# A change to a kernel

A Trainium2 kernel in raw Bass. Each change is traced through the code before it is run; then its result is given, and at the end why.

## The inputs

From the reference program:

~~~python
D_MODEL = 1024
BATCH = 1
SEQ = 1024
DEPTH = 1
POOL_WINDOWS = (2, 4, 8, 16)
POOL_GROUPS = len(POOL_WINDOWS)
POOL_WIDTH = D_MODEL
POOL_GROUP_DIM = POOL_WIDTH // POOL_GROUPS
SSM_EXPAND = 2
SSM_INNER = SSM_EXPAND * D_MODEL
SSM_HEAD_DIM = 64
SSM_HEADS = SSM_INNER // SSM_HEAD_DIM
SSM_GROUPS = 8
SSM_HEADS_PER_GROUP = SSM_HEADS // SSM_GROUPS
SSM_STATE = 128
SSM_CONV = 4
SSM_CHUNK = 128
SSM_CONV_DIM = SSM_INNER + 2 * SSM_GROUPS * SSM_STATE
SSM_NORM_GROUP = SSM_INNER // SSM_GROUPS
N_BRANCHES = 2
SPLITS = (
    POOL_WIDTH,
    POOL_WIDTH + SSM_INNER,
    POOL_WIDTH + SSM_INNER + SSM_CONV_DIM,
    POOL_WIDTH + SSM_INNER + SSM_CONV_DIM + SSM_HEADS,
    POOL_WIDTH + SSM_INNER + SSM_CONV_DIM + SSM_HEADS + D_MODEL,
)
IN_COLS = POOL_WIDTH + SSM_INNER + SSM_CONV_DIM + SSM_HEADS + N_BRANCHES * D_MODEL
PEER_HEADS = 8
PEER_KEYS = 128
PEER_EXPERTS = PEER_KEYS * PEER_KEYS
PEER_QUERY = 256
PEER_HALF = PEER_QUERY // 2
PEER_TOPK = 16
def setup_inputs(seed: int = 0) -> dict:
    key = jax.random.key(seed)
    ks = jax.random.split(key, 20)
    f32 = jnp.float32
    nrm = lambda k, shape, scale: jax.random.normal(k, shape, f32) * scale
    dt0 = jnp.exp(jax.random.uniform(ks[6], (DEPTH, SSM_HEADS), f32)
                  * (math.log(0.1) - math.log(0.001)) + math.log(0.001))
    return {
        "x": nrm(ks[0], (BATCH, SEQ, D_MODEL), 1.0),
        "w_in": nrm(ks[1], (DEPTH, D_MODEL, IN_COLS), D_MODEL ** -0.5),
        "pool_w": nrm(ks[2], (DEPTH, POOL_GROUPS, POOL_GROUP_DIM, POOL_GROUP_DIM), POOL_GROUP_DIM ** -0.5),
        "pool_scale": 1.0 + nrm(ks[3], (DEPTH, POOL_WIDTH), 0.02),
        "conv_w": nrm(ks[4], (DEPTH, SSM_CONV, SSM_CONV_DIM), SSM_CONV ** -0.5),
        "conv_b": nrm(ks[5], (DEPTH, SSM_CONV_DIM), 0.02),
        "dt_bias": dt0 + jnp.log(-jnp.expm1(-dt0)),
        "a_log": jnp.log(jax.random.uniform(ks[7], (DEPTH, SSM_HEADS), f32, 1.0, 16.0)),
        "d_skip": 1.0 + nrm(ks[8], (DEPTH, SSM_HEADS), 0.02),
        "ssm_norm_w": 1.0 + nrm(ks[9], (DEPTH, SSM_INNER), 0.02),
        "ssm_out": nrm(ks[10], (DEPTH, SSM_INNER, D_MODEL), SSM_INNER ** -0.5),
        "w_out": nrm(ks[11], (DEPTH, D_MODEL, D_MODEL), D_MODEL ** -0.5 * DN_BETA),
        "ln1_g": 1.0 + nrm(ks[12], (DEPTH, D_MODEL), 0.02),
        "ln1_b": nrm(ks[13], (DEPTH, D_MODEL), 0.02),
        "w_q": nrm(ks[14], (DEPTH, D_MODEL, PEER_HEADS * PEER_QUERY), D_MODEL ** -0.5),
        "sub_keys": nrm(ks[15], (DEPTH, 2, PEER_KEYS, PEER_HALF), PEER_HALF ** -0.5),
        "expert_u": nrm(ks[16], (DEPTH, PEER_EXPERTS, D_MODEL), D_MODEL ** -0.5),
        "expert_v": nrm(ks[17], (DEPTH, PEER_EXPERTS, D_MODEL), DN_BETA),
        "ln2_g": 1.0 + nrm(ks[18], (DEPTH, D_MODEL), 0.02),
        "ln2_b": nrm(ks[19], (DEPTH, D_MODEL), 0.02),
    }
def setup_inputs(seed=0):
    import zlib
    import numpy as np
    out = dict(_drawn_inputs(seed))
    spreads = {}
    factors = {'pool_scale': 3.237, 'd_skip': 3.517, 'ssm_norm_w': 2.791, 'ln2_g': 2.907, 'ln2_b': 2.842}
    for name, (base, spread) in spreads.items():
        noise = np.random.default_rng([zlib.crc32(name.encode()), seed]).standard_normal(out[name].shape)
        drawn = base * np.exp(spread * noise) if base else spread * noise
        out[name] = __import__('jax').numpy.asarray(drawn.astype(out[name].dtype))
    for name, factor in factors.items():
        out[name] = (out[name] * factor).astype(out[name].dtype)
    return out
~~~

## The kernel

This version passes the check below. Parts that the changes do not touch are left out, as marked.

~~~python
from contextlib import ExitStack
import concourse.bass as bass
from concourse import mybir
ALU = mybir.AluOpType
ACT = mybir.ActivationFunctionType
AX = mybir.AxisListType
F32 = mybir.dt.float32
I32 = mybir.dt.int32
U32 = mybir.dt.uint32
BF16 = mybir.dt.bfloat16
ds = bass.ds
P = 128
SEQ = 1024
D = 1024
KD = D // P
T = 256
NT = T // P
CHUNK = (1, 1, 2, 2, 2)
NC = len(CHUNK)
TILES = SEQ // P
FIRST = [sum(CHUNK[:c]) for c in range(NC + 1)]
WINDOWS = (2, 4, 8, 16)
HALO = 16
INNER = 2 * D
HEADS = 32
HD = 64
GROUPS = 8
HG = HEADS // GROUPS
GW = HG * HD
TAPS = 4
PH = 8
KEYS = 128
TOPK = 16
UNITS = NT * PH
CANDIDATES = ((1, 0, 0, 8), (1, 1, 0, 4), (0, 0, 2, 6), (0, 1, 2, 2),
              (1, 0, 8, 8), (1, 1, 4, 4), (0, 0, 8, 8), (0, 1, 4, 4), (1, 2, 2, 3), (0, 2, 3, 2), (1, 3, 3, 1))
FIRST_CAND = sum(n for _, _, _, n in CANDIDATES[:4])
NCAND = sum(n for _, _, _, n in CANDIDATES)
EXPERTS = KEYS * KEYS
ALPHA = 2.0 ** 0.25
EPS = 1e-5
NEG = -1e30
LOWEST = -3.4028234663852886e38
RING = 4
AJ = 4
BA, BC, BW, BD = 8 * AJ, 12, 4, 8
BLOCKS = BA + BC + BW + BD
MA, MC, MW, MD = 12, 8, 4, 8
TA, TW, TD = 12, 4, 8
ROWS = 12
DIAGS = 8
HALF = P // 2
LEAD = 28
PAIRED = 800
GROUP = 4
LEAD2 = 7
WIDE = 10
AHEAD = 5
TILE = PH * TOPK
PAIRS = TILES * TILE
WIDTHS = ((128, 28, 16, 42, 24), (40, 6, 6, 12, 12), (88, 16, 10, 34, 32), (124, 26, 16, 40, 38), (128, 28, 16, 42, 42))
EARLY = 24
BEGIN = [EARLY + sum(map(sum, WIDTHS[1:c])) - (0 if c else sum(WIDTHS[0])) for c in range(NC)]
END = EARLY + sum(map(sum, WIDTHS[1:]))
PA, PC, PW, PD = 32, 7, 16, 42
ATC = AJ * PA
ATW = ATC + 4 * PC
ATD = ATW + PW
EDGES = (0, ATC, ATW, ATD, ATD + PD, ATD + 2 * PD)
def step(c, off):
    stage = max(n for n in range(5) if EDGES[n] <= max(off, 0))
    length = EDGES[stage + 1] - EDGES[stage]
    return BEGIN[c] + sum(WIDTHS[c][:stage]) + (off - EDGES[stage]) * WIDTHS[c][stage] // length
def position(p):
    c = max(c for c in range(NC) if BEGIN[c] <= p)
    at = p - BEGIN[c]
    for stage, width in enumerate(WIDTHS[c]):
        if at < width:
            return c, EDGES[stage] + at * (EDGES[stage + 1] - EDGES[stage]) // width
        at -= width
def step_of_v(q):
    if q >= PAIRED:
        return q + LEAD2
    return min(q + LEAD, PAIRED)
DECAYS = (7, 8, 10, 11)
CONV = (0, 1, 3, 4)
FILL = 3
def made_main(c, m):
    if CHUNK[c] == NT:
        return True
    if m < AJ * MA:
        return m % MA not in DECAYS[2:]
    return not AJ * MA + MC + 2 <= m < AJ * MA + MC + 4
def made_turn(c, m):
    if m < AJ * TA:
        return not (c < FILL and m % TA in CONV or CHUNK[c] < NT and m % TA in (6, 9))
    return CHUNK[c] == NT or not AJ * TA + 2 <= m < AJ * TA + 4
def ordinals(made, n):
    table, total = [], 0
    for c in range(NC):
        table.append([])
        for m in range(n):
            table[c].append(total)
            total += made(c, m)
    return table + [[total]]
MAIN_AT = ordinals(made_main, AJ * MA + MC + MW + MD)
TURN_AT = ordinals(made_turn, AJ * TA + TW + TD)
def where(q):
    tile = q // TILE
    c = max(c for c in range(NC) if FIRST[c] <= tile)
    return c, tile - FIRST[c], q // TOPK - FIRST[c] * PH
def share_of_pe(p):
    if p >= END:
        return 0.6
    c, off = position(p)
    if off < ATC:
        return SHARES[c][0] if off % PA >= 19 else 0.0
    if off < ATW:
        return 0.0
    if off < ATD:
        return SHARES[c][1]
    return SHARES[c][2] if off < ATD + 30 else SHARES[c][3]
SHARES = ((0.0, 0.0, 0.0, 0.0), (0.3, 0.7, 1.0, 1.0), (0.3, 0.7, 1.0, 1.0), (0.8, 0.8, 1.0, 1.0), (0.8, 0.8, 1.0, 1.0))
# ... lines 124 to 149 left out
SETTLE = 6
# ... lines 151 to 163 left out
BANKED = spans_of_bank()
ON_PE, ORDER, BOTH = assign_rows()
PLACE = {(table, q): n for n, (table, q, _, _) in enumerate(ORDER)}
SCAN_ROWS, ZY_ROWS = 3, 2
GUESTS = SCAN_ROWS + ZY_ROWS
ENTER, LEAVE = 8, 4
def step_of(n):
    table, q, _, _ = ORDER[n]
    return step_of_v(q) if table else q
def guest_span(c, g):
    begin = step(c, ATW if g < SCAN_ROWS else ATD) + ENTER
    return max(begin, 0), BEGIN[c + 1] - LEAVE if c + 1 < NC else PAIRED + 1
def assign_buffers():
    used, place_of, before, entry = {}, [], [], {}
# ... lines 178 to 193 left out
BUFFER_OF, BEFORE, ENTRY, USED = assign_buffers()
def guests_done(c, by_pe, first, last):
    spans = [range(*guest_span(c, g)) for g in range(GUESTS)]
    return max([ORDER[n][3] for g in range(first, last) for n in USED[ROWS + g]
                if step_of(n) in spans[g] and ORDER[n][2] == by_pe], default=0)
PE_ORDER = [q for q in range(PAIRS) if ON_PE[q]]
PE_NUMBER = {q: n for n, q in enumerate(PE_ORDER)}
def build(nc, x, xt, wblocks, wdt, poolw, pscale, convw, convb, dtb, alog, dskip, normw,
          ln1g, ln1b, ln2g, ln2b, subkt, eu, ev, euv, out):
    with ExitStack() as ctx:
        def sb(name, shape, dt=F32):
            return ctx.enter_context(nc.sbuf_tensor(name, shape, dt))
        def pb(name):
            return ctx.enter_context(nc.psum_tensor(name, [P, 512], F32))
        def sem(name):
            return ctx.enter_context(nc.semaphore(name))
        main = pb("main0"), pb("main1")
        turn = pb("turn0"), pb("turn1")
        hbank = ctx.enter_context(nc.psum_tensor("hbank", [P, D], F32))
        ybank, stbank = hbank[:, 0:512], hbank[:, 512:1024]
# ... lines 214 to 228 left out
        ident, upper, ones = sb("ident", [P, P]), sb("upper", [P, P]), sb("ones", [P, P])
# ... lines 230 to 245 left out
        BT, CT = sb("BT", [P, 2, T]), sb("CT", [P, 2, T])
# ... lines 247 to 252 left out
        merged = sb("merged", [P, KD, T])
        state = sb("state", [P, INNER])
        lexp = sb("lexp", [P, 2, HG, P])
        gps, asb = (lexp[:, b, :, :].rearrange("p h l -> p (h l)").rearrange("p (a t) -> p a t", a=2) for b in range(2))
        pooled = asb
        mm = sb("mm", [P, 2, HG, P])
        praw = mm[:, :, :, :].rearrange("p b h l -> p (b h l)")[:, 0:2 * (HALO + T)].rearrange("p (a t) -> p a t", a=2)
        scr = sb("scr", [P, 4 * (HALO + T)])
        psa, psb = (scr[:, a * 2 * (HALO + T):(a + 1) * 2 * (HALO + T)].rearrange("p (a t) -> p a t", a=2) for a in range(2))
        xd, xdd = (scr[:, a * 2 * GW:(a + 1) * 2 * GW].rearrange("p (b n) -> p b n", b=2) for a in range(2))
        yt1, yt2 = sb("yt1", [P, GW]), sb("yt2", [P, GW])
        NTH = NT * HEADS
        dtv, dte, dtu, dtl = (yt2[:, a * NTH:(a + 1) * NTH] for a in range(4))
        dt_ = sb("dt_", [P, NTH])
        adt = sb("adt", [P, NTH])
        adtc = sb("adtc", [P, NT, 2 * HG])
        nacum, eacum, dst, cdec = (sb(n, [P, NTH]) for n in ("nacum", "eacum", "dst", "cdec"))
        rms = sb("rms", [P, 4])
        rmsr = sb("rmsr", [P, 4])
        late = sb("late", [P, INNER // P * T])
        yT = late[:, :].rearrange("p (k t) -> p k t", k=INNER // P)
        qT = late[:, 0:1024].rearrange("p (b s t) -> p b s t", b=2, s=2)
        ssb = late[:, 1024:2048].rearrange("p (b r n) -> p b r n", b=2, r=4)
        picked = late[:, 2048:2048 + TOPK * NCAND]
        snext = late[:, 3608:3608 + 2 * KEYS].rearrange("p (s n) -> p s n", s=2)
# ... lines 278 to 306 left out
        BOTHS = len(both)
# ... lines 308 to 321 left out
        main_free = sem("main_free")
        w_made = sem("w_made")
        turn_ready = sem("turn_ready")
        turn_free = sem("turn_free")
        conv_raw = sem("conv_raw")
        conv_first, conv_sum, conv_out = sem("conv_first"), sem("conv_sum"), sem("conv_out")
        pool_raw, pool_done = sem("pool_raw"), sem("pool_done")
        dt_proj, dt_abs, dt_exp, dt_u, dt_ln = (sem(n) for n in ("dt_proj", "dt_abs", "dt_exp", "dt_u", "dt_ln"))
        adt_ready, acum_ready, dec_in, dec_ready = (sem(n) for n in ("adt_ready", "acum_ready", "dec_in", "dec_ready"))
        adtc_ready = sem("adtc_ready")
        l_ready = sem("l_ready")
        m_done = sem("m_done")
        h_banked = sem("h_banked")
        y_ready, y_free, st_ready, st_used = sem("y_ready"), sem("y_free"), sem("st_ready"), sem("st_used")
        ddiag_ready, gated = sem("ddiag_ready"), sem("gated")
        rms_sqrt, rms_rstd = sem("rms_sqrt"), sem("rms_rstd")
        yn_ready = sem("yn_ready")
        pair_merged = sem("pair_merged")
        ln1_var, ln1_std, h_ready = sem("ln1_var"), sem("ln1_std"), sem("h_ready")
# ... lines 341 to 350 left out
        BANKS = 2
        TURNED = 10
        STATE = 1
        NCONST = 10
        def spread(ap, n):
            s = list(ap.shape)
            return ap.unsqueeze(len(s)).to_broadcast(s + [n])
        def heads(table, t, j, gg):
            return table[:, ds(t * HEADS + j * 2 * HG + gg * HG, HG)]
        def weave(slots, front, per_slot=1, after=0, rest=True):
            for n, _ in enumerate(slots):
                if n >= after:
                    for _ in range(per_slot):
                        next(front, None)
            if rest:
                for _ in front:
                    pass
        def mains(c, m):
            return MAIN_AT[c + m // len(MAIN_AT[0])][m % len(MAIN_AT[0])]
        def turns(c, m):
            return TURN_AT[c + m // len(TURN_AT[0])][m % len(TURN_AT[0])]
        def scans(c, j, s):
            return 2 * AJ * FIRST[c] + 2 * CHUNK[c] * j + s
        def emptied(eng, c, m):
            eng.wait_ge(main_free, mains(c, m) + BANKS)
        def unturned(eng, c, m):
            eng.wait_ge(turn_free, turns(c, m) + BANKS)
        def conv_tile(n):
            return (xs[:, 0:2, :], xs[:, 2:4, :], BT, CT)[n]
        def place(c, x):
            return lambda off: step(c, x + off)
        def row(table, q):
            if q >= PAIRED:
                n = q - PAIRED
                return both[n % BOTHS][:, table * D:(table + 1) * D], both_ready[n % BOTHS], (n // BOTHS + 1) * 16
            r, turns_ = BUFFER_OF[PLACE[table, q]]
            return rows[r], row_ready[r], (turns_ + 1) * 16
        def number(table, q):
            if q >= PAIRED:
                return BOTH[q - PAIRED][2]
            return ORDER[PLACE[table, q]][3]
        def groups_before(q):
            return q // TOPK if q < PAIRED else PAIRED // TOPK + (q - PAIRED) // GROUP
        def rows_of_pe(q):
            return sum(ON_PE[:q])
        block = ctx.enter_context(nc.Block())
        @block.sync
        def _(sp):
            def load_blocks(c, b):
                for r in range(RING):
                    sp.wait_ge(block_done, c * BLOCKS + b + r + 1)
                    sp.dma_start(ring[r][:, :, :], wblocks[ds(b + r, 1), :, :].rearrange("o p (k n) -> (o p) k n", k=KD)
                                 ).then_inc(w_ready[r], 16)
                    if c == 0 and b == 0 and r == 1:
                        load_constants()
            def load_constants():
                for dst_, src in ((wdt_s[:, :, :], wdt), (dtb_s[:, :], dtb.to_broadcast([P, HEADS])),
                                  (a_s[:, :], alog.to_broadcast([P, HEADS])), (cw[:, :, :], convw),
                                  (cbias[:, :], convb), (psc[:, :], pscale), (nw[:, :], normw),
                                  (dsk[:, :], dskip), (subk[:, :, :], subkt),
                                  (lng2[:, :], ln2g.to_broadcast([P, D]))):
                    sp.dma_start(dst_, src).then_inc(const_dma, 16)
            def load_xt(c):
                sp.dma_start(xT[:, :, 0:CHUNK[c] * P], xt[:, :, ds(FIRST[c] * P, CHUNK[c] * P)]).then_inc(xt_ready, 16)
            def superchunk(c):
                for j in range(AJ):
# ... lines 417 to 426 left out
                sp.wait_ge(turn_ready, turns(c, AJ * TA) + TURNED)
                sp.dma_start(xres[:, 0:CHUNK[c], :], x[ds(FIRST[c] * P, CHUNK[c] * P), :].rearrange("(t p) d -> p t d", p=P)).then_inc(xres_ready, 16)
                sp.dma_start(lng1, ln1g.to_broadcast([P, D])).then_inc(xres_ready, 16)
                sp.dma_start(lnb1, ln1b.to_broadcast([P, D])).then_inc(xres_ready, 16)
                for m in range(2):
                    load_blocks(c, BA + 8 + m * 4)
                sp.wait_ge(block_done, c * BLOCKS + BA + BC + RING)
            def rest(c):
                for m in range(2):
                    load_blocks(c, BA + 16 + m * 4)
# ... lines 437 to 444 left out
        def _(pool):
            pool.memset(ones[:, :], 1.0).then_inc(const_made, 1)
            pool.memset(mask[:, :], 0.0).then_inc(const_made, 1)
            pool.wait_ge(const_dma, 16 * NCONST)
            pool.memset(ident[:, :], 0.0).then_inc(const_made, 1)
            pool.wait_ge(const_made, 3)
            pool.affine_select(out=ident[:, :], in_=ident[:, :], compare_op=ALU.not_equal, fill=1.0, base=0,
# ... lines 452 to 456 left out
            pool.iota(iota[:, :], pattern=[[EXPERTS, NCAND]], base=0, channel_multiplier=0,
                      allow_small_or_imprecise_dtypes=True).then_inc(const_made, 1)
            for w in range(4):
                pool.iota(pfix[:, w, :], pattern=[[1, 16]], base=1, channel_multiplier=0,
                          allow_small_or_imprecise_dtypes=True).then_inc(const_made, 1)
            for n, (table, q, _, _) in enumerate(ORDER):
                (c, _, u), k = where(q), q % TOPK
# ... lines 464 to 478 left out
            for n, (q, _, _) in enumerate(BOTH):
                (c, _, u), k = where(q), q % TOPK
                r = n % BOTHS
                if n == 0:
                    pool.wait_ge(block_done, NC * BLOCKS + RING)
                    pool.wait_ge(idx_ready, NC * 2)
                if n == RING + 4:
                    pool.wait_ge(row_free, guests_done(NC - 1, False, SCAN_ROWS, GUESTS))
                    pool.wait_ge(row_free_pe, guests_done(NC - 1, True, SCAN_ROWS, GUESTS))
                if n == WIDE:
                    pool.wait_ge(row_free, sum(not by_pe for _, _, by_pe, _ in ORDER))
# ... lines 490 to 497 left out
        def _(pe):
            def block_in(c, turns, n):
                pe.wait_ge(w_ready[n % RING], (c * (BLOCKS // RING) + turns + n // RING + 1) * 16)
                return ring[n % RING]
            def bank(c, m, n):
                pe.wait_ge(main_free, mains(c, m + n) + 1)
                return main[mains(c, m + n) % BANKS]
            def turn_bank(c, m, n):
                pe.wait_ge(turn_free, turns(c, m + n) + 1)
                return turn[turns(c, m + n) % BANKS]
            def channels(c, dst_, w, src):
                tc = CHUNK[c] * P
                for ct in range(2):
                    for k in range(KD):
                        last = pe.matmul(dst_[:, ct * tc:(ct + 1) * tc], w[:, k, ct * P:(ct + 1) * P], src[:, k, 0:tc],
                                         start=(k == 0), stop=(k == KD - 1))
                return last
            def tokens(c, dst_, w, src):
                for t in range(CHUNK[c]):
                    for k in range(KD):
                        last = pe.matmul(dst_[:, t * 256:(t + 1) * 256], src[:, k, t * P:(t + 1) * P], w[:, k, :],
                                         start=(k == 0), stop=(k == KD - 1))
                return last
            def dt_product(c):
                pe.wait_ge(xt_ready, (c + 1) * 16)
                pe.wait_ge(st_used, scans(c, 0, 0) + STATE)
                for t in range(CHUNK[c]):
                    for k in range(KD):
                        last = pe.matmul(stbank[:, 256 + t * HEADS:256 + (t + 1) * HEADS], xT[:, k, t * P:(t + 1) * P],
                                         wdt_s[:, k, :], start=(k == 0), stop=(k == KD - 1))
                last.then_inc(dt_proj, 1)
            def dt_sums(c):
                pe.wait_ge(adt_ready, c + 1)
                nth = CHUNK[c] * HEADS
                pe.matmul(stbank[:, 320:320 + nth], upper[:, :], adt[:, 0:nth], start=True, stop=True)
                pe.matmul(stbank[:, 384:384 + nth], ones[:, :], adt[:, 0:nth], start=True, stop=True).then_inc(acum_ready, 1)
            def scan_scores(c, j, s):
                t, gg = s // 2, s % 2
                lbank = bank(c, j * MA, DECAYS[s])
                pe.matmul(lbank[:, :], ident_short[:, :], mask4, start=True, stop=False,
                          skip_group_check=True)
                for h in range(HG):
                    last = pe.matmul(lbank[:, h * P:(h + 1) * P],
                                     adtc[:, t, gg * HG + h:gg * HG + h + 1].to_broadcast([P, P]), upper[:, :],
                                     start=False, stop=(h == HG - 1), skip_group_check=True)
                last.then_inc(l_ready, 1)
            def scan_outputs(c, j, s):
                t, gg = s // 2, s % 2
                n = scans(c, j, s)
                pe.wait_ge(m_done, n + 3)
                pe.wait_ge(y_free, n + 1)
                if s >= 2:
                    pe.wait_ge(st_used, n - 1 + STATE)
                if s == 0:
                    pe.wait_ge(ddiag_ready, c * AJ + j + 1)
                pe.matmul(ybank[:, GW:2 * GW], CT[:, gg, t * P:(t + 1) * P],
                          state[:, ds(j * 2 * GW + gg * GW, GW)], start=True, stop=False, skip_group_check=True)
                for ct in range(2):
                    pe.matmul(ybank[:, ct * P:(ct + 1) * P], xs[:, 2 * gg + ct, t * P:(t + 1) * P],
                              ddiag[:, 2 * gg + ct, :], start=False, stop=False, skip_group_check=True)
                for h in range(HG):
                    last = pe.matmul(ybank[:, h * HD:(h + 1) * HD], mm[:, s % 2, h, :],
                                     xd[:, s % 2, h * HD:(h + 1) * HD], start=False, stop=(h == HG - 1),
                                     skip_group_check=True)
                last.then_inc(y_ready, 1)
                pe.wait_ge(st_used, n + STATE)
                pe.matmul(stbank[:, 0:GW], btok[:, t, gg * P:(gg + 1) * P], xdd[:, s % 2, :],
                          start=True, stop=True).then_inc(st_ready, 1)
            def convolve(c, j, n):
                pe.wait_ge(conv_raw, (c - FILL) * 4 * AJ + j * 4 + n + 1)
                dst_ = turn_bank(c, j * TA, CONV[n])
                tc = CHUNK[c] * P
                for ct in range(2):
                    for k in range(TAPS):
                        last = pe.matmul(dst_[:, ct * tc:(ct + 1) * tc], cdiag[:, ct, k, :], craw[:, n % 2, ct, k:k + tc],
                                         start=(k == 0), stop=(k == TAPS - 1))
                last.then_inc(turn_ready, 1)
# ... lines 575 to 591 left out
            def until(p):
                nonlocal at
                while at < PAIRS and step_of_v(at) < p:
                    if ON_PE[at]:
                        sum_row(at)
                    at += 1
# ... lines 598 to 616 left out
            def front_a2(c, j):
# ... lines 618 to 634 left out
                for t in range(nt):
                    for ct in range(2):
                        last = pe.transpose(dst_[:, t * 256 + ct * P:t * 256 + (ct + 1) * P],
                                            BT[:, ct, t * P:(t + 1) * P], ident[:, :])
                last.then_inc(turn_ready, 1)
                for t in range(nt):
                    dst_ = turn_bank(c, j * TA, 8 + t)
                    for gg in range(2):
                        last = pe.matmul(dst_[:, gg * P:(gg + 1) * P], BT[:, gg, t * P:(t + 1) * P],
                                         CT[:, gg, t * P:(t + 1) * P], start=True, stop=True)
                    last.then_inc(turn_ready, 1)
                pe.wait_ge(adtc_ready, c * AJ + j + 1)
                unturned(pe, c, j * TA + 8)
                scan_scores(c, j, 0)
                for s in range(2 * nt):
                    if s < 2 * nt - 1:
                        scan_scores(c, j, s + 1)
                    until(o((22, 25, 28, 30)[s]))
                    if c and j == 0 and s == 0:
                        pe.wait_ge(row_free, number(0, BEGIN[c] - 1))
                    scan_outputs(c, j, s)
# ... lines 656 to 658 left out
            def front_a3(c, j):
                until(step(c, (j + 1) * PA + 3))
                pe.wait_ge(yn_ready, c * AJ + j + 1)
                for gg in range(2):
                    dst_ = turn_bank(c, j * TA, 10 + gg)
                    for ct in range(2):
                        for t in range(CHUNK[c]):
                            last = pe.transpose(dst_[:, (ct * CHUNK[c] + t) * P:(ct * CHUNK[c] + t + 1) * P],
                                                yg[:, t, gg * GW + ct * P:gg * GW + (ct + 1) * P], ident[:, :])
                    last.then_inc(turn_ready, 1)
# ... lines 669 to 716 left out
                def query(i, hh):
                    w = block_in(c, (BA + BC + BW) // RING + i, hh)
                    dst_ = bank(c, AJ * MA + MC + MW + i * 4, hh)
                    channels(c, dst_, w, hT).then_inc(block_done, 1)
                def score(i, hh):
                    emptied(pe, c, AJ * MA + MC + MW + i * 4 + hh + 1)
                    dst_ = turn_bank(c, AJ * TA + TW + i * 4, hh)
                    for t in range(CHUNK[c]):
                        for side in range(2):
                            n = t * 2 + side
                            last = pe.matmul(dst_[:, n * KEYS:(n + 1) * KEYS], qT[:, hh % 2, side, t * P:(t + 1) * P],
                                             subk[:, side, :], start=True, stop=True)
                    last.then_inc(turn_ready, 1)
# ... lines 730 to 794 left out
        def _(act):
            def filled(c, blocks, m):
                act.wait_ge(block_done, c * BLOCKS + blocks + RING)
                return main[mains(c, m) % BANKS]
            def turned(c, m, n):
                act.wait_ge(turn_ready, turns(c, m + n) + 1 + TURNED)
                return turn[turns(c, m + n) % BANKS]
# ... lines 802 to 816 left out
            def conv_weights(c, j, n):
                if c < FILL:
                    return
                for ct in range(2):
                    for k in range(TAPS):
                        last = act.activation(cdiag[:, ct, k, :], ident[:, :], ACT.Copy,
                                              scale=cw[:, ds(j * 8 + n * 2 + ct, 1), k:k + 1].rearrange("p a b -> p (a b)"))
                last.then_inc(conv_raw, 1)
            def raw_conv(c, j, n):
# ... lines 826 to 837 left out
                if c < FILL:
                    last.then_inc(conv_first, 1)
            def front_dt(c, part):
                nth = CHUNK[c] * HEADS
                if part == 0:
                    act.wait_ge(dt_abs, c + 1)
                    act.activation(dte[:, 0:nth], dte[:, 0:nth], ACT.Exp).then_inc(dt_exp, 1)
                elif part == 1:
                    act.wait_ge(dt_u, c + 1)
                    act.activation(dtl[:, 0:nth], dtu[:, 0:nth], ACT.Ln).then_inc(dt_ln, 1)
                else:
                    act.wait_ge(dec_in, c + 1)
                    act.activation(dst[:, 0:nth], dst[:, 0:nth], ACT.Exp)
                    act.activation(eacum[:, 0:nth], stbank[:, 320:320 + nth], ACT.Exp)
                    act.activation(cdec[:, 0:nth], stbank[:, 384:384 + nth], ACT.Exp).then_inc(dec_ready, 1)
            at = 0
            def bank_h(n):
                c, first, p, _ = BANKED[n]
                of, t, _ = where(p)
                act.wait_ge(h_ready, p // TILE + 1)
                if first:
                    act.wait_ge(y_free, 2 * AJ * (FIRST[c] + CHUNK[c]) + 1)
                    act.wait_ge(st_used, 2 * AJ * (FIRST[c] + CHUNK[c]) + STATE)
                    act.drain()
                else:
                    act.wait_ge(row_free, number(0, BANKED[n - 1][3] - 1))
                for half in range(2):
                    last = act.copy(hbank[:, half * 512:(half + 1) * 512], hb[of % 2][:, t, half * 512:(half + 1) * 512])
                last.then_inc(h_banked, 1)
            def gelu(q, n):
                b, k = q // TOPK % 2, q % TOPK
                if q >= PAIRED:
                    act.wait_ge(dot_done, q + n - PAIRED)
                else:
                    act.wait_ge(row_free, number(0, q + n - 1))
                act.activation(hgel[:, b, k:k + n], hdot[:, b, k:k + n], ACT.Gelu).then_inc(gelu_ready, 1)
            def diagonal(q):
                n, g = PE_NUMBER[q], q // TOPK
                act.wait_ge(hact_ready, groups_before(q) + 1)
                if n >= DIAGS:
                    act.wait_ge(row_free_pe, n - DIAGS + 1)
                act.activation(vdiag[:, n % DIAGS, :], spots[:, :], ACT.Copy,
                               scale=hact[:, g % 2, q % TOPK:q % TOPK + 1]).then_inc(vdiag_ready, 1)
            def tile_std(t):
                act.wait_ge(ln2_var, t + 1)
                act.activation(pstd[:, :], pstd[:, :], ACT.Sqrt).then_inc(ln2_std, 1)
            def tile_out(t):
                act.wait_ge(out_ready, t + 1)
                act.dma_start(out[ds(t * P, P), :], acc[t % 2][:, :]).then_inc(out_done, 16)
            def until(p):
                nonlocal at
# ... lines 889 to 914 left out
            def front_a1(c, j):
# ... lines 916 to 920 left out
                if c and j == 0:
                    act.wait_ge(row_free, guests_done(c - 1, False, 0, GUESTS))
                    if guests_done(c - 1, True, 0, GUESTS):
                        act.wait_ge(row_free_pe, guests_done(c - 1, True, 0, GUESTS))
                act.copy(praw[:, :, HALO:HALO + tc], src).then_inc(main_free, 1)
                act.copy(praw[:, :, 0:HALO], tail)
# ... lines 927 to 929 left out
                src = filled(c, j * 8 + 2, j * MA + 1)[:, 0:2 * tc].rearrange("p (a t) -> p a t", a=2)
                act.activation(gps[:, :, 0:tc], src, ACT.Sigmoid).then_inc(main_free, 1)
                if j:
                    until(o(5))
# ... lines 934 to 946 left out
            def silu_z(c, j, g):
                nt = CHUNK[c]
                src = filled(c, j * 8 + 7 + g, j * MA + 6 + 3 * g)[:, 0:nt * GW].rearrange("p (t n) -> p t n", t=nt)
                act.activation(zs[:, 0:nt, g * GW:(g + 1) * GW], src, ACT.Silu).then_inc(main_free, 1)
            def front_a2(c, j):
                o = place(c, j * PA)
# ... lines 953 to 972 left out
                for t in range(nt):
                    act.copy(xtok[:, t, :], turned(c, j * TA, 5 + t)[:, :]).then_inc(turn_free, 1)
                act.copy(btok[:, 0:nt, :], turned(c, j * TA, 7)[:, 0:nt * 256].rearrange("p (t n) -> p t n", t=nt)
                         ).then_inc(turn_free, 1)
                until(o(20))
                for t in range(nt):
                    act.copy(cbs[:, 2 * t:2 * t + 2, :],
                             turned(c, j * TA, 8 + t)[:, 0:2 * P].rearrange("p (g l) -> p g l", g=2)).then_inc(turn_free, 1)
            def decays(c, j, s):
                n = scans(c, j, s)
                act.wait_ge(l_ready, n + 1)
                act.wait_ge(m_done, n + 1)
                t, gg = s // 2, s % 2
                lbank = main[mains(c, j * MA + DECAYS[s]) % BANKS]
                for h in range(HG):
                    last = act.activation(lexp[:, s % 2, h, :], lbank[:, h * P:(h + 1) * P], ACT.Exp,
                                          bias=nacum[:, ds(t * HEADS + j * 2 * HG + gg * HG + h, 1)])
                last.then_inc(main_free, 1)
            def front_a3(c, j):
                o = place(c, j * PA)
                steps = 2 * CHUNK[c]
                for s in range(steps):
# ... lines 995 to 999 left out
                for s in range(steps):
                    act.wait_ge(gated, scans(c, j, s) + 1)
                    act.activation(yT[:, j * 4 + s, 0:GW], yg[:, s // 2, (s % 2) * GW:(s % 2 + 1) * GW], ACT.Square,
                                   accum_out=rms[:, s:s + 1])
# ... lines 1004 to 1011 left out
            def turned_y(c, j):
                tc = CHUNK[c] * P
                for gg in range(2):
                    src = turned(c, j * TA, 10 + gg)
                    for ct in range(2):
                        k = j * 4 + gg * 2 + ct
                        last = act.activation(yT[:, ds(k, 1), 0:tc], src[:, ct * tc:(ct + 1) * tc].unsqueeze(1), ACT.Copy,
                                              scale=nw[:, ds(k, 1)])
                    last.then_inc(turn_free, 1)
# ... lines 1021 to 1051 left out
            def front_d(c):
                def query(i, hh):
                    tc = CHUNK[c] * P
                    src = filled(c, BA + BC + BW + i * 4 + hh + 1, AJ * MA + MC + MW + i * 4 + hh
                                 )[:, 0:2 * tc].rearrange("p (a t) -> p a t", a=2)
                    act.copy(qT[:, hh % 2, :, 0:tc], src).then_inc(main_free, 1)
                def score(i, hh):
                    n = 2 * CHUNK[c]
                    src = turned(c, AJ * TA + TW + i * 4, hh)[:, 0:n * KEYS].rearrange("p (a n) -> p a n", a=n)
                    act.wait_ge(topk_done, c * PH + i * 4 + hh + 1)
                    act.copy(ssb[:, hh % 2, 0:n, :], src).then_inc(turn_free, 1)
                def exps(i):
                    act.wait_ge(sm_in, c * 2 + i + 1)
                    all_ = bex[:, 0:4 * CHUNK[c], :]
                    act.activation(all_, all_, ACT.Exp).then_inc(sm_exp, 1)
# ... lines 1067 to 1110 left out
                exps(1)
            act.dma_start(lnb2[:, :], ln2b.to_broadcast([P, D])).then_inc(out_done, 16)
            act.sem_inc(main_free, BANKS)
            act.sem_inc(turn_free, BANKS)
# ... lines 1115 to 1129 left out
        def _(dve):
            def front_dt(c):
# ... lines 1132 to 1143 left out
                dve.wait_ge(dt_exp, c + 1)
                dve.tensor_scalar(u, e, 1.0, None, ALU.add).then_inc(dt_u, 1)
                dve.drain()
                dve.tensor_scalar(dt, u, -1.0, None, ALU.add)
# ... lines 1148 to 1156 left out
                dve.drain()
                dve.scalar_tensor_tensor(out=dt, in0=v, scalar=0.0, in1=l, op0=ALU.max, op1=ALU.add)
                dve.drain()
                dve.tensor_tensor(ad.rearrange("p (t h) -> p t h", t=nt), dt.rearrange("p (t h) -> p t h", t=nt),
                                  a_s[:, :].unsqueeze(1).to_broadcast([P, nt, HEADS]), ALU.mult).then_inc(adt_ready, 1)
                yield
                dve.wait_ge(acum_ready, c + 1)
                dve.tensor_scalar(na, stbank[:, 320:320 + nth], -1.0, None, ALU.mult)
                dve.drain()
                dve.tensor_tensor(de, stbank[:, 384:384 + nth], na, ALU.add).then_inc(dec_in, 1)
                yield
                dve.wait_ge(dec_ready, c + 1)
                dve.tensor_tensor(de, de, dt, ALU.mult)
                dve.drain()
            def pooling(c, j, first):
                dve.wait_ge(pool_raw, c * AJ + j + 1)
                if c and j == 0 and guests_done(c - 1, True, 0, GUESTS):
                    dve.wait_ge(row_free_pe, guests_done(c - 1, True, 0, GUESTS))
                tc = CHUNK[c] * P
                E = HALO + tc
                src, dst_, reach = praw, psa, 1
# ... lines 1178 to 1198 left out
            def convolution(c, j, n):
# ... lines 1200 to 1202 left out
                for k in range(TAPS - 1):
                    for ct in range(2):
                        w = cw[:, ds(j * 8 + n * 2 + ct, 1), k:k + 1].rearrange("p a b -> p (a b)")
                        last = dve.scalar_tensor_tensor(out=dst_[:, ct, :], in0=craw[:, n % 2, ct, k:k + tc], scalar=w,
                                                        in1=dst_[:, ct, :], op0=ALU.mult, op1=ALU.add)
                    if k < TAPS - 2:
                        dve.drain()
                last.then_inc(conv_sum, 1)
                yield
            def merge_pool(c, j):
                unturned(dve, c, j * TA + 3)
                tc = CHUNK[c] * P
                dve.tensor_tensor(merged[:, ds(j * 2, 2), 0:tc], asb[:, :, 0:tc], gps[:, :, 0:tc], ALU.mult)
                for t in range(CHUNK[c]):
                    last = dve.tensor_copy(adtc[:, t, :], adt[:, ds(t * HEADS + j * 2 * HG, 2 * HG)])
                last.then_inc(adtc_ready, 1)
                yield
            def scan_pre(c, j, s):
                t, gg = s // 2, s % 2
                n = scans(c, j, s)
                xv = xtok[:, t, gg * GW:(gg + 1) * GW].rearrange("p (h d) -> p h d", h=HG)
                dve.tensor_tensor(xd[:, s % 2, :].rearrange("p (h d) -> p h d", h=HG), xv,
                                  spread(heads(dt_, t, j, gg), HD), ALU.mult)
                dve.tensor_tensor(xdd[:, s % 2, :].rearrange("p (h d) -> p h d", h=HG), xv,
                                  spread(heads(dst, t, j, gg), HD), ALU.mult)
                yield
                emptied(dve, c, j * MA + DECAYS[s] + 1)
                dve.tensor_tensor(mm[:, s % 2, :, :], lexp[:, s % 2, :, :],
                                  cbs[:, s, :].unsqueeze(1).to_broadcast([P, HG, P]), ALU.mult).then_inc(m_done, 1)
                yield
            def scan_post(c, j, s):
# ... lines 1234 to 1243 left out
                dve.drain()
                dve.tensor_tensor(yt1[:, :], yt1[:, :], ybank[:, 0:GW], ALU.add).then_inc(y_free, 1)
                dve.wait_ge(st_ready, n + 1)
                dve.tensor_tensor(st, st, stbank[:, 0:GW], ALU.add).then_inc(st_used, 1)
                yield
                dve.drain()
                y = yg[:, t, gg * GW:(gg + 1) * GW]
                if s == 1:
                    emptied(dve, c, j * MA + 10)
                dve.tensor_tensor(y, yt1[:, :], zs[:, t, gg * GW:(gg + 1) * GW], ALU.mult).then_inc(gated, 1)
                yield
            def rms_scale(c, j):
                steps = 2 * CHUNK[c]
                yield
                dve.wait_ge(rms_sqrt, c * AJ + j + 1)
                dve.reciprocal(rmsr[:, 0:steps], rms[:, 0:steps]).then_inc(rms_rstd, 1)
                yield
            def scan(c, j):
                unturned(dve, c, j * TA + 8)
                yield from scan_pre(c, j, 0)
                steps = 2 * CHUNK[c]
                for s in range(steps):
                    if s < steps - 1:
                        yield from scan_pre(c, j, s + 1)
                    yield from scan_post(c, j, s)
                yield from rms_scale(c, j)
            def front_pair(c, q):
                tc = CHUNK[c] * P
                g, m = (a[:, q % 2, :, :].rearrange("p a b -> p (a b)")[:, 0:2 * tc].rearrange("p (a t) -> p a t", a=2)
                        for a in (lexp, mm))
                dst_ = merged[:, 2 * q:2 * q + 2, 0:tc]
                emptied(dve, c, AJ * MA + 2 * q + 2)
                dve.tensor_tensor(m, m, g, ALU.mult)
                dve.drain()
                dve.tensor_tensor(dst_, dst_, m, ALU.add).then_inc(pair_merged, 1)
                yield
            def front_w(c):
                for t in range(CHUNK[c]):
# ... lines 1282 to 1292 left out
                    dve.drain()
                    dve.tensor_scalar(lstd[:, t:t + 1], mv[:, t, 1:2], EPS, None, ALU.add).then_inc(ln1_var, 1)
                    yield
                    dve.wait_ge(ln1_std, FIRST[c] + t + 1)
# ... lines 1297 to 1328 left out
            def candidates(c):
# ... lines 1330 to 1363 left out
                dve.tensor_tensor(bex[:, 0:n_u, :], bm[:, 0:n_u, :], bm[:, 0:n_u, 0:1].to_broadcast([P, n_u, TOPK]),
                                  ALU.subtract).then_inc(sm_in, 1)
                dve.drain()
                yield
            def pick(u, units, k, n):
                shape = [P, units, 8, n]
                apart = picked[:, 0:units * 8 * n]
                at_ = posf[:, u:u + units, k:k + 8].unsqueeze(3).to_broadcast(shape)
                expert = candi[:, u:u + units, 0:n].unsqueeze(2).to_broadcast(shape)
                dve.tensor_tensor(apart.bitcast(I32).rearrange("p (u k n) -> p u k n", u=units, k=8), expert, at_, ALU.subtract)
                dve.drain()
                dve.tensor_reduce(self_[:, u:u + units, k:k + 8],
                                  apart.bitcast(U32).rearrange("p (u k n) -> p u k n", u=units, k=8), AX.X, ALU.min)
                dve.drain()
# ... lines 1378 to 1400 left out
            def front_d(c, i):
                for hh in range(4):
                    yield from side_topk(c, i, hh)
                yield from candidates(c)
                yield from choose(c, i)
# ... lines 1406 to 1418 left out
            def weights(q, n):
                g, k = divmod(q, TOPK)
                b = g % 2
                c, _, u = where(q)
                dve.wait_ge(gelu_ready, groups_before(q) + 1)
                dve.tensor_tensor(hact[:, b:b + 1, k:k + n], hgel[:, b:b + 1, k:k + n],
                                  gate[c % 2][:, ds(u, 1), k:k + n], ALU.mult).then_inc(hact_ready, 1)
            summed = weighed = 0
            def sum_row(q):
# ... lines 1428 to 1437 left out
                dve.scalar_tensor_tensor(out=a, in0=r, scalar=hact[:, g % 2, k:k + 1],
                                         in1=a, op0=ALU.mult, op1=ALU.add).then_inc(row_free, 1)
                summed = number(1, q)
            def start_tile(t):
                c, at, _ = where(t * TILE)
                h = hb[c % 2][:, at, :]
                dve.wait_ge(out_done, max(t, 1) * 16)
                dve.tensor_scalar(acc[t % 2][:, :], h, ALPHA, None, ALU.mult)
                dve.drain()
            def finish_tile(t):
# ... lines 1448 to 1461 left out
                dve.drain()
                dve.tensor_scalar(pstd[:, :], pmv[:, 1:2], EPS, None, ALU.add).then_inc(ln2_var, 1)
                yield
                yield
# ... lines 1466 to 1500 left out
            def until(p):
                nonlocal at
                for o in range(at, p):
                    pair(o)
                at = max(at, p)
            def weave(p, front, steps):
                nonlocal at
                start, done = at, 0
                for o in range(start, p):
                    pair(o)
                    while done * (p - start) < (o + 1 - start) * steps:
                        next(front, None)
                        done += 1
                at = max(at, p)
                for _ in front:
                    pass
# ... lines 1517 to 1519 left out
            dve.sem_inc(topk_done, 2)
            dve.memset(eps[:, :], EPS)
            dve.memset(ctail[:, :, :], 0.0)
            dve.memset(ptail[:, :, :], 0.0)
            dve.memset(state[:, :], 0.0)
            dve.drain()
            dve.wait_ge(const_made, 11)
            dve.tensor_copy(ident_short[:, :], ident[:, :])
            dve.tensor_tensor(spots[:, :], ident[:, 0:HALF], ident[:, HALF:P], ALU.add)
            dve.tensor_copy(mask_short[:, :], mask[:, :])
            for w in range(4):
                dve.tensor_scalar(pfix[:, w, :], pfix[:, w, :], float(WINDOWS[w]), None, ALU.min)
            dve.drain()
            dve.reciprocal(pfix[:, :, :], pfix[:, :, :])
            dve.drain()
            for w in range(4):
                dve.tensor_scalar(pfix[:, w, :], pfix[:, w, :], float(WINDOWS[w]), None, ALU.mult)
            dve.wait_ge(const_dma, 16 * NCONST)
            dve.wait_ge(a_made, 1)
# ... lines 1539 to 1576 left out
_OUT = (1, SEQ, D)
def kernel(**inputs):
# ... lines 1579 to 1585 left out
    def blk(w, col):
        return w[:, col:col + 256].reshape(KD, P, 256).transpose(1, 0, 2).reshape(P, KD * 256)
# ... lines 1588 to 1597 left out
    def by_block(v):
        v = v.reshape(-1, 4096)
        cols = []
        for j in range(AJ):
            for c0 in (512 * j, 512 * j + 256, INNER + 256 * j, INNER + D + 256 * j):
                cols += [v[:, c0:c0 + P], v[:, c0 + P:c0 + 2 * P]]
        return np.stack(cols, 0).transpose(2, 0, 1)
# ... lines 1605 to 1624 left out
    args = [nc.dram_tensor(k, v.shape, mybir.dt.from_np(v.dtype), kind="ExternalInput").ap() for k, v in arrays.items()]
    args.append(nc.dram_tensor("h_out", (SEQ, D), F32, kind="ExternalOutput").ap())
# ... lines 1627 to 1630 left out
~~~

## The check

Each version is built for the chip and then run in the instruction-level simulator with its race detector on. The run must end, and the outputs must be finite and agree with the reference within bounds. A version can fail by a data race, a semaphore race, a deadlock, NaN or inf, wrong values, a read of memory that it has not written, or a refusal by the build. The simulator fills memory that was never written with NaN and refuses most reads of bytes that still belong to an earlier tile.

## Change 1, to the kernel above

~~~diff
--- before.py
+++ after.py
@@ -262,10 +262,11 @@
         xd, xdd = (scr[:, a * 2 * GW:(a + 1) * 2 * GW].rearrange("p (b n) -> p b n", b=2) for a in range(2))
         yt1, yt2 = sb("yt1", [P, GW]), sb("yt2", [P, GW])
         NTH = NT * HEADS
+        CUT = 3 * HEADS
         dtv, dte, dtu, dtl = (yt2[:, a * NTH:(a + 1) * NTH] for a in range(4))
         dt_ = sb("dt_", [P, NTH])
         adt = sb("adt", [P, NTH])
-        adtc = sb("adtc", [P, NT, 2 * HG])
+        cuts, which = sb("cuts", [P, NT, P], BF16), sb("which", [P, HEADS], BF16)
         nacum, eacum, dst, cdec = (sb(n, [P, NTH]) for n in ("nacum", "eacum", "dst", "cdec"))
         rms = sb("rms", [P, 4])
         rmsr = sb("rmsr", [P, 4])
@@ -328,7 +329,7 @@
         pool_raw, pool_done = sem("pool_raw"), sem("pool_done")
         dt_proj, dt_abs, dt_exp, dt_u, dt_ln = (sem(n) for n in ("dt_proj", "dt_abs", "dt_exp", "dt_u", "dt_ln"))
         adt_ready, acum_ready, dec_in, dec_ready = (sem(n) for n in ("adt_ready", "acum_ready", "dec_in", "dec_ready"))
-        adtc_ready = sem("adtc_ready")
+        cuts_ready = sem("cuts_ready")
         l_ready = sem("l_ready")
         m_done = sem("m_done")
         h_banked = sem("h_banked")
@@ -530,16 +531,22 @@
                 pe.wait_ge(adt_ready, c + 1)
                 nth = CHUNK[c] * HEADS
                 pe.matmul(stbank[:, 320:320 + nth], upper[:, :], adt[:, 0:nth], start=True, stop=True)
-                pe.matmul(stbank[:, 384:384 + nth], ones[:, :], adt[:, 0:nth], start=True, stop=True).then_inc(acum_ready, 1)
+                pe.matmul(stbank[:, 384:384 + nth], ones[:, :], adt[:, 0:nth], start=True, stop=True)
+                pe.wait_ge(y_free, scans(c, 0, 0) + 1)
+                for t in range(CHUNK[c]):
+                    for part in range(3):
+                        last = pe.matmul(ybank[part * HEADS:(part + 1) * HEADS, t * P:(t + 1) * P],
+                                         adt[:, t * HEADS:(t + 1) * HEADS], upper[:, :], start=True, stop=True)
+                last.then_inc(acum_ready, 1)
             def scan_scores(c, j, s):
                 t, gg = s // 2, s % 2
                 lbank = bank(c, j * MA, DECAYS[s])
                 pe.matmul(lbank[:, :], ident_short[:, :], mask4, start=True, stop=False,
                           skip_group_check=True)
                 for h in range(HG):
-                    last = pe.matmul(lbank[:, h * P:(h + 1) * P],
-                                     adtc[:, t, gg * HG + h:gg * HG + h + 1].to_broadcast([P, P]), upper[:, :],
-                                     start=False, stop=(h == HG - 1), skip_group_check=True)
+                    head = j * 2 * HG + gg * HG + h
+                    last = pe.matmul(lbank[:, h * P:(h + 1) * P], which[0:CUT, head:head + 1].to_broadcast([CUT, P]),
+                                     cuts[0:CUT, t, :], start=False, stop=(h == HG - 1), skip_group_check=True)
                 last.then_inc(l_ready, 1)
             def scan_outputs(c, j, s):
                 t, gg = s // 2, s % 2
@@ -643,7 +650,7 @@
                         last = pe.matmul(dst_[:, gg * P:(gg + 1) * P], BT[:, gg, t * P:(t + 1) * P],
                                          CT[:, gg, t * P:(t + 1) * P], start=True, stop=True)
                     last.then_inc(turn_ready, 1)
-                pe.wait_ge(adtc_ready, c * AJ + j + 1)
+                pe.wait_ge(cuts_ready, c + 1)
                 unturned(pe, c, j * TA + 8)
                 scan_scores(c, j, 0)
                 for s in range(2 * nt):
@@ -858,6 +865,8 @@
                 if first:
                     act.wait_ge(y_free, 2 * AJ * (FIRST[c] + CHUNK[c]) + 1)
                     act.wait_ge(st_used, 2 * AJ * (FIRST[c] + CHUNK[c]) + STATE)
+                    if c + 1 < NC:
+                        act.wait_ge(cuts_ready, c + 2)
                     act.drain()
                 else:
                     act.wait_ge(row_free, number(0, BANKED[n - 1][3] - 1))
@@ -1165,6 +1174,19 @@
                 dve.drain()
                 dve.tensor_tensor(de, stbank[:, 384:384 + nth], na, ALU.add).then_inc(dec_in, 1)
                 yield
+                sums, rest = ybank[:, 0:nt * P], yt1[:, 0:nt * P]
+                cut = cuts[:, 0:nt, :].rearrange("p t l -> p (t l)")
+                mid, low = slice(HEADS, 2 * HEADS), slice(2 * HEADS, CUT)
+                dve.tensor_copy(cut[0:CUT, :], sums[0:CUT, :])
+                dve.drain()
+                dve.tensor_tensor(rest[0:CUT, :], sums[0:CUT, :], cut[0:CUT, :], ALU.subtract)
+                dve.drain()
+                dve.tensor_copy(cut[mid, :], rest[mid, :])
+                dve.tensor_copy(cut[low, :], rest[low, :])
+                dve.drain()
+                dve.tensor_tensor(rest[low, :], rest[low, :], cut[low, :], ALU.subtract)
+                dve.drain()
+                dve.tensor_copy(cut[low, :], rest[low, :]).then_inc(cuts_ready, 1)
                 dve.wait_ge(dec_ready, c + 1)
                 dve.tensor_tensor(de, de, dt, ALU.mult)
                 dve.drain()
@@ -1213,9 +1235,6 @@
                 unturned(dve, c, j * TA + 3)
                 tc = CHUNK[c] * P
                 dve.tensor_tensor(merged[:, ds(j * 2, 2), 0:tc], asb[:, :, 0:tc], gps[:, :, 0:tc], ALU.mult)
-                for t in range(CHUNK[c]):
-                    last = dve.tensor_copy(adtc[:, t, :], adt[:, ds(t * HEADS + j * 2 * HG, 2 * HG)])
-                last.then_inc(adtc_ready, 1)
                 yield
             def scan_pre(c, j, s):
                 t, gg = s // 2, s % 2
@@ -1526,6 +1545,9 @@
             dve.wait_ge(const_made, 11)
             dve.tensor_copy(ident_short[:, :], ident[:, :])
             dve.tensor_tensor(spots[:, :], ident[:, 0:HALF], ident[:, HALF:P], ALU.add)
+            dve.tensor_tensor(yt1[:, 0:HEADS], ident[:, 0:HEADS], ident[:, HEADS:2 * HEADS], ALU.add)
+            dve.drain()
+            dve.tensor_tensor(which[:, :], yt1[:, 0:HEADS], ident[:, 2 * HEADS:CUT], ALU.add)
             dve.tensor_copy(mask_short[:, :], mask[:, :])
             for w in range(4):
                 dve.tensor_scalar(pfix[:, w, :], pfix[:, w, :], float(WINDOWS[w]), None, ALU.min)
~~~

### Trace

1. Hunks in order.
   - `CUT = 96`. `adtc` is replaced by `cuts` ([P, NT, P] bf16) and `which` ([P, 32] bf16).
   - Semaphore `adtc_ready` becomes `cuts_ready`.
   - `dt_sums` gains a wait on `y_free` and three 32-partition products per token tile into `ybank`. `acum_ready` moves to the last of them.
   - `scan_scores` now multiplies `which` by `cuts`.
   - `front_a2` on PE waits for `cuts_ready >= c + 1`.
   - `bank_h` waits for `cuts_ready >= c + 2`.
   - DVE `front_dt` splits `ybank` into three bf16 parts, using `yt1`.
   - `merge_pool` loses its copies and its increment.
   - Setup builds `which` through `yt1`.

2. Is the arithmetic the same? Before, row m of the product held the sum over k of adt[k]·upper[k, n], for every m.
   - Now each `ybank` part holds that sum with heads on partitions. Partitions 0–31, 32–63 and 64–95 hold copies.
   - `cut[0:CUT]` takes bf16(s), and `rest` = s − bf16(s). The mid rows become bf16(rest). The low rows become bf16(rest), then `rest[low]` is reduced and cut again.
   - The parts are therefore high, middle and low, about 24 bits in all.
   - `which[p, head]` is the sum of three identity slices: 1 at p = head, head + 32 and head + 64. For j=3, gg=1, h=3 the head is 24+4+3 = 31, which is in range. The product sums the three parts onto all 128 rows, so values agree.

3. Are the operands legal?
   - Outputs start at partitions 0, 32 and 64. The Trainium skill's TensorE page allows output start partitions 0/32/64/96 as column tiles.
   - Each `start=True` clears written-bits over one bank and the written quadrant, not data. With t=1 the columns of t=0 survive, and nothing there accumulates.
   - `lhsT` [96, 128] and `rhs` [96, 128] are both bf16.
   - The subtraction has one PSUM input, `sums`. The SBUF pair `rest[low]`, `cut[low]` starts in one quadrant. Writes to `cuts` are in SBUF, so narrow elements are fine.

4. Who writes the new bytes before their first read?
   - `which` is written in setup after `const_made` 11. Its inputs in `yt1` are separated by `dve.drain()`. Later drains and the `cuts_ready` increment follow on the same queue.
   - PE reads `which[0:CUT]` and `cuts[0:CUT, t, :]` only after `pe.wait_ge(cuts_ready, c + 1)`. For a one-tile chunk only t=0 is written and read. Rows 96–127 are not read. Nothing unwritten is touched.

5. Can `ybank` be overwritten too early?
   - `dt_sums(c)` waits for `y_free >= scans(c,0,0)+1`: 1 for c=0, 9 for c=1, 17 for c=2, 49 for c=4. `scan_outputs` uses the same count for its first trip, so every earlier read is finished.
   - `dt_product` already waits for `st_used` of the same scans. DVE increments that after `y_free`, so the new wait adds no later event.
   - Before its first `scan_outputs`, PE passes `cuts_ready`, so DVE has read `sums`. ACT's reads in `front_dt` are in `stbank`, the other bank of `hbank`.

6. Does `bank_h` overwrite the sums? Its first copy for chunk c now waits for `cuts_ready >= c + 2`, the cuts of chunk c+1. With c=4 the wait is skipped, because no later sums exist. That closes the overwrite.
   Could the wait hang? DVE would need a banked row, or another signal that ACT raises only after `bank_h`, between the `yield` after `dec_in` and the cuts. Those schedules (`spans_of_bank`, `pair`, the weaving calls) are left out. The printed lines do not show a hang.

7. Rewriting `cuts`: DVE reaches the next chunk's cuts after `acum_ready`. PE raises that after all earlier `scan_scores`, and matmuls complete in program order, so the rewrite is ordered. `yt1` is 256 wide and nt*P is at most 256. Its printed users are all DVE, and the scans that use it are over by then.

8. What else did `adtc_ready` carry? The removed increment stood after this read in `merge_pool`:
   `dve.tensor_tensor(merged[...], asb[:, :, 0:tc], gps[:, :, 0:tc], ALU.mult)`.
   - `gps, asb` are `lexp[:, b, :, :]` for b=0, 1. So `merge_pool(c, j)` reads both halves of `lexp`.
   - ACT overwrites those halves in `decays(c, j, 0)` and `decays(c, j, 1)`, writing `lexp[:, s % 2, h, :]`.
   - The old chain was: DVE `adtc_ready` at c*AJ+j+1, then PE's wait, then `scan_scores` with `l_ready`, then ACT's `act.wait_ge(l_ready, n + 1)`. It ordered the read before the write for each j.

9. Does a remaining wait replace it? Take c=0, j=0.
   - PE waits for `cuts_ready >= 1`, raised in `front_dt` once per chunk. For j=1, 2, 3 the value is already met, so it says nothing about those merges.
   - `unturned(pe, c, j * TA + 8)` counts turn tiles freed. The printed frees are ACT copies, not the merge.
   - `decays` also waits for `m_done >= n + 1`. `scan_outputs` needs n+3 after scan n, so the count runs two ahead. For s=0 it asks only for scan n−2, and for s=1 likewise, which is before this j's merge when a group has two scans. With four (c=3, j=1, s=0: scans(3,1,0)=36, `m_done >= 37`) the last two scans of j=0 need not even be over.
   - `main_free` is raised by ACT's own reads. No printed wait replaces the chain.

10. Could another signal order it by transitivity?
   - For c < 3 DVE raises `conv_sum`; a merge placed before the last convolution would be ordered by ACT's wait, if that wait stands before the decays. The DVE sequence and `silu_conv` are left out.
   - For c = 3, 4 the convolutions are on PE (`convolve`). Only `row_free`, met through `gelu` inside ACT's `until(o(20))`, could order it. `until` and the DVE weaving are left out.
   - In chunk 0, BEGIN[0] = 24 − 238 = −214, so the first stage has no row work at all and only the convolution path remains.

   The question stays open on a hidden path. On the printed lines the ordering edge is gone.

11. Remaining: `adt` for chunk c+1 is written after DVE has passed `acum_ready` of chunk c, so PE's new reads of `adt` are finished. No printed user of `adtc` remains.

12. Weighing: the new arithmetic, the PSUM use and the handover of `cuts` all close. The fault met first is the lost edge from `merge_pool`'s read of `gps`/`asb` to `decays`' writes of `lexp`, a write after read between DVE and ACT. Hidden convolution or row waits may still cover it, so the forecast is uncertain but leans to a data race on `lexp`.

Verdict before the run: it fails with a data race (chance of passing: 42 in 100).

### Result

The version failed with a data race.

~~~text
RaceCondition: Single-core race (core 0)
WRITE(lexp) without proper synchronization with prior op READ(lexp) which is DVE instruction #68, but this WRITE is only synchronized with DVE instructions through #67.
Prior Instruction I-23466 : DVE TensorTensor wait:S[turn_free]>=3 out=[dt.float32@merged_set:[[2048, 128], [256, 2], [1, 128]]] in=[dt.float32@lexp_set+512:[[1024, 128], [256, 2], [1, 128]], dt.float32@lexp_set:[[1024, 128], [256, 2], [1, 128]]] op=AluOpType.mult 
Current Instruction I-18818 : ACT Activation wait:S[m_done]>=1 out=[dt.float32@lexp_set:[[1024, 128], [1, 128]]] in=[dt.float32@main1_set:[[512, 128], [1, 128]], dt.float32@nacum_set:[[64, 128], [1, 1]], 1, 0] func=ActivationFunctionType.Exp 
~~~

## Trying a fix

Steps 8 and 9 found this. DVE #68, the read of `lexp` in `merge_pool`, carries `turn_free>=3`, from `unturned(dve, c, j * TA + 3)` at c=0, j=0. The overlapping write is `decays` with s=0, h=0, whose `m_done>=1` is n+1 for n=0.

~~~diff
--- before.py
+++ after.py
@@ -331,4 +331,5 @@
         adt_ready, acum_ready, dec_in, dec_ready = (sem(n) for n in ("adt_ready", "acum_ready", "dec_in", "dec_ready"))
         cuts_ready = sem("cuts_ready")
+        gates_read = sem("gates_read")
         l_ready = sem("l_ready")
         m_done = sem("m_done")
@@ -652,4 +653,5 @@
                     last.then_inc(turn_ready, 1)
                 pe.wait_ge(cuts_ready, c + 1)
+                pe.wait_ge(gates_read, c * AJ + j + 1)
                 unturned(pe, c, j * TA + 8)
                 scan_scores(c, j, 0)
@@ -1235,5 +1237,5 @@
                 unturned(dve, c, j * TA + 3)
                 tc = CHUNK[c] * P
-                dve.tensor_tensor(merged[:, ds(j * 2, 2), 0:tc], asb[:, :, 0:tc], gps[:, :, 0:tc], ALU.mult)
+                dve.tensor_tensor(merged[:, ds(j * 2, 2), 0:tc], asb[:, :, 0:tc], gps[:, :, 0:tc], ALU.mult).then_inc(gates_read, 1)
                 yield
             def scan_pre(c, j, s):
~~~

Each merge now raises `gates_read` once, and PE waits for c*AJ+j+1 before `scan_scores(c, j, 0)`; `l_ready` carries the order to ACT's writes. Count and places match the removed `adtc_ready`, so this wait should add no deadlock. It costs one more semaphore. The larger risk is a second fault that this race hid: the `cuts_ready` wait in `bank_h` against left-out schedules, or the borrowed `ybank` and `yt1`. Passing is likelier than not. Chance of passing: 77 in 100.

The patched version passed the check.

The run confirms that `gates_read` orders the printed pair and that neither the kept `bank_h` wait nor the `ybank` and `yt1` reuse failed in the simulator; the patched version was not run on a chip. It cures the fault. PE's scores cannot start before the merge, as before the change; a wait in `decays` at s = 0 would hold back only ACT directly, and PE and DVE only where they wait for ACT's later signals. The new arithmetic stays whole.

## Why change 1 failed

The deciding rule is that an overwrite must be ordered after another engine's read of the same bytes. It comes from the message and from the Trainium skill's overview, which calls unsynchronized access to the same memory a real hazard. Before the change `adtc_ready`, raised behind the merge on DVE, protected these lines through PE and `l_ready`. The values on a chip could therefore be wrong.

The trace in hindsight. The forecast was right. Step 8 decided it, listing what else the removed `adtc_ready` carried.

One clause of step 9 is false of the products that `m_done` counts: "the last two scans of j=0 need not even be over". With the two-ahead count that step states, `m_done >= 37` needs 35 products, scans 0 to 34. By that wait alone, of 34 and 35 only scan 35's product may be outstanding.

Step 10 left a convolution or row wait open as cover, resting on left-out lines. The result settles that for c = 0, j = 0: none ordered the pair. Its "Only `row_free`" for c = 3, 4 is too narrow: ACT's `diagonal` waits for `hact_ready`, which DVE raises too. Steps 6 and 7 also lean on unprinted schedules. The patched version keeps the `bank_h` wait and the `yt1` reuse and passes in the simulator, so neither hangs nor races there.

To carry over. When a change removes a semaphore along with the data it announced, list every earlier read and write on the raising engine that the old chain also ordered, aliased views such as `gps` and `asb` included, and find the wait that now orders each.
